# A change to a kernel

A Trainium2 kernel in Tile for eight cores. Each change is traced through the code before it is run; then its result is given, and at the end why.

## The inputs

From the reference program:

~~~python
D_MODEL = 1024
BATCH = 1
SEQ = 2048
DEPTH = 1
CHUNK = 64
SUB_CHUNK = 16
N_SUB = CHUNK // SUB_CHUNK
N_MEM = 256
M_HEADS = 4
M_DK = 128
M_DV = 128
M_QK = M_HEADS * M_DK
M_WIDTH = M_HEADS * M_DV
CONV_W = 4
G_HEADS = 4
G_DK = 64
G_DV = 128
G_QK = G_HEADS * G_DK
G_WIDTH = G_HEADS * G_DV
G_RANK = 16
G_TAU = 16.0
MIX_WIDTH = M_WIDTH + G_WIDTH
X_HEADS = 4
X_DH = D_MODEL // X_HEADS
D_FF = 4 * D_MODEL
ALPHA = (2.0 * DEPTH) ** 0.25
BETA = (8.0 * DEPTH) ** -0.25
LN_EPS = 1e-5
IN_SIZES = (M_QK, M_QK, M_WIDTH, M_WIDTH, M_HEADS, M_HEADS, G_QK, G_QK, G_WIDTH, G_WIDTH, G_RANK)
IN_COLS = sum(IN_SIZES)
IN_SPLITS = tuple(int(s) for s in np.cumsum(IN_SIZES)[:-1])
kernel_name = "hymba_mlstm_gla_deepnorm_memxattn"
_first_inputs = setup_float32
_narrow_inputs = setup_float32
~~~

The reference program's inputs, by name, type and shape, before any split over the cores:

~~~text
x: bfloat16 [1, 2048, 1024]
mem: bfloat16 [1, 256, 1024]
ln_in_g: bfloat16 [1024]
ln_in_b: bfloat16 [1024]
w_in: bfloat16 [1, 1024, 3608]
conv_w: bfloat16 [1, 4, 1024]
conv_b: bfloat16 [1, 1024]
m_i_bias: bfloat16 [1, 4]
m_f_bias: bfloat16 [1, 4]
m_norm_g: bfloat16 [1, 512]
g_lr_w: bfloat16 [1, 16, 256]
g_lr_b: bfloat16 [1, 256]
g_norm_g: bfloat16 [1, 512]
w_out: bfloat16 [1, 1024, 1024]
ln1_g: bfloat16 [1, 1024]
ln1_b: bfloat16 [1, 1024]
x_wq: bfloat16 [1, 1024, 1024]
x_wk: bfloat16 [1, 1024, 1024]
x_wv: bfloat16 [1, 1024, 1024]
x_wo: bfloat16 [1, 1024, 1024]
ln2_g: bfloat16 [1, 1024]
ln2_b: bfloat16 [1, 1024]
w_ff1: bfloat16 [1, 1024, 4096]
w_ff2: bfloat16 [1, 4096, 1024]
ln3_g: bfloat16 [1, 1024]
ln3_b: bfloat16 [1, 1024]
~~~

## The kernel

This version passes the check below. Parts that the changes do not touch are left out, as marked.

~~~python
import math
import ml_dtypes
import numpy as np
import concourse.bass as bass
from concourse import mybir
from concourse.libnrt import ArmIdentity, get_dma_mask_from_physical
BF = mybir.dt.bfloat16
F32 = mybir.dt.float32
AF = mybir.ActivationFunctionType
OP = mybir.AluOpType
AX = mybir.AxisListType
ALL8 = ("core_a", "core_b", "hbm")
ALPHA = 2.0 ** 0.25
EPS = 1e-5
LEVELS = (64, 32, 16, 8, 4, 2, 1)
FINE = (16, 8, 4, 2, 1, 0)
C_LV = 0
C_PREF = 7 * 128
C_SUF = 8 * 128
C_ONE = 9 * 128
C_ID = 10 * 128
C_CM = 11 * 128
C_SEL = 12 * 128
C_MSK = 16 * 128
C_END = 16 * 128 + 6 * 32
R_NEG = 0
R_BET = 9
R_HALO = 9 + 72
R_END = 9 + 72 + 8
def input_shard_spec():
    return {
        "x": (None, ALL8, None),
        "x_wk": (None, None, ALL8),
        "x_wv": (None, None, ALL8),
    }
# ... lines 36 to 38 left out
    tab = np.zeros((128, C_END), np.float32)
# ... lines 40 to 53 left out
    tt = np.arange(32)[None, :]
# ... lines 55 to 61 left out
def rank_table():
    tab = np.zeros((8, R_END), np.float32)
    for r in range(8):
        if r:
            tab[r, R_HALO + r - 1] = 1.0
        for q in range(8):
            tab[r, R_NEG + q] = 0.0 if q < r else -1e30
            for j in range(8):
                tab[r, R_BET + q * 8 + j] = 1.0 if q < j < r else 0.0
        for j in range(8):
            tab[r, R_BET + 64 + j] = 1.0 if j < r else 0.0
    return tab
def kernel(tc, ins, outs):
    nc = tc.nc
    out = outs[0]
    V, S, G, T = nc.vector, nc.scalar, nc.gpsimd, nc.tensor
# ... lines 78 to 80 left out
    PS = bass.MemoryType.PSUM
    groups = [list(range(8))]
    with tc.tile_pool(name="keep", bufs=1) as kp, tc.tile_pool(
        name="wts", bufs=7
    ) as wp, tc.tile_pool(name="ln", bufs=2) as lp, tc.tile_pool(
        name="ps", bufs=8, space=PS
    ) as pp, tc.manual_schedule(engines={mybir.EngineType.PE, mybir.EngineType.Pool}):
        def bank(dtype=F32):
            return pp.tile([128, 512 if dtype == F32 else 1024], dtype, tag="b", name="bk")
        def raw(i):
            return getattr(i, "ins", i)
        def dep(later, earlier, sync=True):
            cls = mybir.DependencyClass.Sync if sync else mybir.DependencyClass.NoSync
            tc.add_manual_dep(raw(later), raw(earlier).name, mybir.DependencyInfo(cls, mybir.DependencyReason.DATA), reason="pacing")
        wq_hist = []
        def paced(i):
            if len(wq_hist) >= 2:
                dep(i, wq_hist[-2])
            wq_hist.append(i)
            return i
        def wtile(src, cols=512, pool=None, eng=None):
            t = (pool or wp).tile([128, 4096 // cols, cols], BF, tag="w", name="w", bufs=7 if pool in (None, wp) else 3)
            paced((eng or nc.sync).dma_start(out=t[:], in_=src.rearrange("(a p) c -> p a c", p=128)))
            return t
        def wtile2(src, pool=None):
            return wtile(src, 1024, pool)
        cb = kp.tile([128, C_END], BF, name="cb")
        rt = kp.tile([128, R_END], F32, name="rt")
        idf = kp.tile([128, 128], F32, name="idf")
        vT = kp.tile([128, 88], F32, name="vT")
        eps = kp.tile([128, 8], F32, name="eps")
        hT = kp.tile([128, 8, 260], BF, name="hT")
        h1T = kp.tile([128, 8, 256], BF, name="h1T")
        kvall = kp.tile([128, 8, 512], BF, name="kvall")
        hall = kp.tile([128, 8, 24], BF, name="hall")
        scall = kp.tile([128, 8, 10], F32, name="scall")
        ident = cb[:, C_ID : C_ID + 128]
        V.memset(eps[:, 0:1], EPS)
        V.memset(eps[:, 1:2], EPS / (ALPHA * ALPHA))
        wrm = kp.tile([128, 512], BF, name="wrm")
        G.memset(wrm[:], 1.0)
        def warm(n):
            if n:
                p = bank()
                for _ in range(n):
                    T.matmul(p[:], wrm[:, 0:128], wrm[:], start=True, stop=True, skip_group_check=True)
        aggr = [None]
        rstd = [None]
        def ln_stats(halves, n, epscol, after=None):
            m = len(halves)
            st = lp.tile([128, m, 6], F32, tag="st%d" % m, name="st")
# ... lines 132 to 135 left out
            mv = lp.tile([128, 2], F32, tag="mv", name="mv")
            aggr[0] = V.bn_aggr(mv[:n], st[:n].rearrange("p a b -> p (a b)"))
            rs = lp.tile([128, 2], F32, tag="rs", name="rs")
# ... lines 139 to 142 left out
        def ln_norm(halves, epscol, after=None):
            mv, rs = ln_stats(halves, 128, epscol, after)
            xh = lp.tile([128, 1024], BF, tag="xh", name="xh")
            V.tensor_scalar(xh[:, 0:512], halves[0], mv[:, 0:1], rs[:, 0:1], OP.subtract, OP.mult)
            S.activation(xh[:, 512:1024], halves[1], AF.Identity, bias=rs[:, 1:2], scale=rs[:, 0:1])
            return xh
        def ln_T(xh, dst, off, gcol, tt, after=None):
            pts = [bank(BF), bank(BF)]
            sl = {0: 0, 1: 1, 2: 2, 3: 3, 4: 4, 5: 0, 6: 1, 7: 2}
# ... lines 152 to 163 left out
        with tc.tile_pool(name="mix", bufs=1) as mp:
            def share(tag, shape, name, dt=BF):
                return mp.tile(shape, dt, tag=tag, name=name)
            stall = mp.tile([128, 8, 772], BF, name="stall")
            xt = share("x", [128, 2, 1024], "x")
            x = xt[:]
            memt = mp.tile([128, 2, 1024], BF, name="mem")
            mem = memt[:]
            xin = ins["x"][0].rearrange("(a p) d -> p a d", p=128)
            cm = tc.collective(replica_groups=groups, shared_outs=[kvall[:], scall[:], stall[:], hall[:]], sems=4)
            cc = cm.__enter__()
            wi = ins["w_in"][0]
            nc.sync.dma_start(out=x[:, 0:1], in_=xin[:, 0:1, :])
            S.dma_start(out=x[:, 1:2], in_=xin[:, 1:2, :])
            vrow = mp.tile([128, 128], BF, name="vrow")
            vrow2 = mp.tile([128, 128], BF, name="vrow2")
# ... lines 180 to 186 left out
            wg = mp.tile([128, 8, 80], BF, name="wg")
# ... lines 188 to 191 left out
            glw = mp.tile([128, 256], BF, name="glw")
            G.dma_start(out=glw[0:16, :], in_=ins["g_lr_w"][0])
            G.dma_start(out=glw[16:17, :], in_=ins["g_lr_b"][:, :])
            gbias = mp.tile([128, 2], BF, name="gbias")
# ... lines 196 to 212 left out
            gbc = mp.tile([128, 1024], BF, name="gbc")
# ... lines 214 to 226 left out
            glrT = mp.tile([128, 256], BF, name="glrT")
            V.memset(glrT[0:32, :], 1.0)
            ones4 = mp.tile([128, 256], F32, name="ones4")
            V.memset(ones4[0:4, :], 1.0)
            sel4 = mp.tile([128, 128], F32, name="sel4")
            V.memset(sel4[0:4, :], 1.0)
            AT = mp.tile([128, 2, 2, 2, 128], BF, name="AT")
            vp = mp.tile([128, 2, 4, 130], BF, name="vp")
            Sg = mp.tile([128, 2, 256], BF, name="Sg")
            MXS = mp.tile([128, 256], BF, name="MXS")
# ... lines 237 to 242 left out
            for tt in range(2):
                mv, rs = ln_stats([x[:, tt, 0:512], x[:, tt, 512:1024]], 128, 0, after=aggr[0])
                xh = lp.tile([128, 1024], BF, tag="xh", name="xh")
# ... lines 246 to 252 left out
            if True:
                hsend = mp.tile([128, 24], BF, name="hsend")
                V.tensor_copy(hsend[:].rearrange("p (k t) -> p k t", k=8), hT[:, :, 257:260])
                inc = cc.remote_dma_broadcast_einops(hall[:], hsend[:], remote_sem=cc.sems[3], repeat="R p f -> S p R f")
                cc.wait_inc(cc.sems[3], inc, acquire=[hall[:]])
                G.memset(vp[:, :, :, 128:130], 1.0)
                G.memset(MXS[:], 0.0)
                G.memset(Sg[:], 0.0)
# ... lines 261 to 263 left out
                def projT(w, ci, dst, n0, n1, scale=None, act=False):
                    p = bank()
                    for k in range(8):
                        T.matmul(p[:, 0 : n1 - n0], w[:, k, ci * 128 : (ci + 1) * 128], hT[:, k, n0:n1], start=(k == 0), stop=(k == 7))
                    if act:
                        dep(S.activation(dst, p[:, 0 : n1 - n0], AF.Copy, scale=scale or 1.0), w9_exp, sync=False)
                    elif scale:
                        V.tensor_scalar(dst, p[:, 0 : n1 - n0], scale, None, OP.mult)
                    else:
                        V.tensor_copy(dst, p[:, 0 : n1 - n0])
                def projN(w, tt):
                    p = bank()
                    for k in range(8):
                        T.matmul(p[:], hT[:, k, 4 + tt * 128 : 132 + tt * 128], w[:, k, :], start=(k == 0), stop=(k == 7))
                    return p
                qk = share("t4", [128, 8, 256], "qk")
                def pre(w, c, keep):
                    p = bank()
                    for k in range(8):
                        T.matmul(p[:, 0:259], w[:, k, (c % 4) * 128 : (c % 4 + 1) * 128], hT[:, k, 1:260], start=(k == 0), stop=(k == 7))
                    if keep:
                        S.activation(u[:, c % 4, 1:260], p[:, 0:259], AF.Copy)
                        S.activation(acc[:, c, :], p[:, 0:256], AF.Identity, bias=vT[:, 32 + c : 33 + c], scale=vT[:, c : c + 1])
                    else:
                        i = S.activation(acc[:, c, :], p[:, 0:256], AF.Identity, bias=vT[:, 32 + c : 33 + c], scale=vT[:, c : c + 1])
                        dep(i, elast, sync=False)
                        taps(c, p[:, 0:259])
                def taps(c, src, after=None):
                    for j in range(1, 4):
                        i = V.scalar_tensor_tensor(acc[:, c, :], src[:, j : j + 256], vT[:, j * 8 + c : j * 8 + c + 1], acc[:, c, :], OP.mult, OP.add)
                        if after is not None:
                            dep(i, after, sync=False)
                def conv(c, dst):
                    i = S.activation(dst, acc[:, c, :], AF.Silu)
                    dep(i, elast, sync=False)
                def m_v(tt):
                    p = projN(w_mv, tt)
                    S.copy(vp[:, tt, :, 0:128], p[:].rearrange("p (h e) -> p h e", h=4))
# ... lines 302 to 308 left out
                hsel = mp.tile([128, 24, 8], F32, name="hsel")
                h3 = mp.tile([128, 24], F32, name="h3")
# ... lines 311 to 329 left out
                la = mp.tile([128, 2, 256], BF, name="la")
# ... lines 331 to 334 left out
                bb = mp.tile([128, 256], F32, name="bb")
                ccm = mp.tile([128, 256], F32, name="ccm")
                mm = mp.tile([128, 256], F32, name="mm")
# ... lines 338 to 341 left out
                dg8 = mp.tile([128, 8], F32, name="dg8")
# ... lines 343 to 348 left out
                sc = mp.tile([128, 10], F32, name="sc")
                V.tensor_copy(sc[:, 0:4], pr[:, 0:4])
                V.tensor_copy(sc[:, 6:10], pr[:, 4:8])
                cT = mp.tile([128, 2, 4], F32, name="cT")
                V.tensor_scalar(cT[:].rearrange("p a b -> p (a b)"), pr[:, 8:16], -0.5 * math.log(128.0), None, OP.add)
                kwt = mp.tile([128, 2, 4], F32, name="kwt")
                V.tensor_tensor(kwt[:], cT[:], sc[:, 6:10].unsqueeze(1).to_broadcast([128, 2, 4]), OP.subtract)
                S.activation(kwt[:], kwt[:], AF.Exp)
                E = share("E", [128, 2, 2, 10, 128], "E")
# ... lines 358 to 381 left out
                inc = cc.remote_dma_broadcast_einops(scall[:], sc[:], remote_sem=cc.sems[1], repeat="R p f -> S p R f")
                cc.wait_inc(cc.sems[1], inc, acquire=[scall[:]])
                T1 = mp.tile([128, 9, 6, 8], F32, name="T1")
                scv = scall[:, :, 0:6].rearrange("p j h -> p h j")
                betw = rt[:, R_BET : R_BET + 72].rearrange("p (r j) -> p r j", j=8)
                i = V.tensor_tensor(T1[:], scv.unsqueeze(1).to_broadcast([128, 9, 6, 8]), betw.unsqueeze(2).to_broadcast([128, 9, 6, 8]), OP.mult)
                A9 = mp.tile([128, 9, 6], F32, name="A9")
                V.tensor_reduce(A9[:].rearrange("p r h -> p (r h)"), T1[:].rearrange("p r h j -> p (r h) j"), AX.X, OP.add)
                V.tensor_tensor(A9[:, 0:8, 0:4], A9[:, 0:8, 0:4], scall[:, :, 0:4], OP.add)
                V.tensor_tensor(A9[:, 0:8, 0:4], A9[:, 0:8, 0:4], scall[:, :, 6:10], OP.add)
                V.tensor_tensor(A9[:], A9[:], rt[:, R_NEG : R_NEG + 9].unsqueeze(2).to_broadcast([128, 9, 6]), OP.add)
                m0 = mp.tile([128, 6], F32, name="m0")
                V.memset(m0[:], 0.0)
                V.tensor_reduce(m0[:, 0:4], A9[:, :, 0:4].rearrange("p r h -> p h r"), AX.X, OP.max)
                w9 = mp.tile([128, 9, 6], F32, name="w9")
                V.tensor_tensor(w9[:], A9[:], m0[:].unsqueeze(1).to_broadcast([128, 9, 6]), OP.subtract)
                w9_exp = S.activation(w9[:], w9[:], AF.Exp)
                Dw = mp.tile([128, 7, 6, 128], BF, name="Dw")
                def scale_diag(r):
                    G.tensor_tensor(Dw[:, r], ident.unsqueeze(1).to_broadcast([128, 6, 128]), w9[:, r, :].unsqueeze(2).to_broadcast([128, 6, 128]), OP.mult)
                for r in range(7):
                    scale_diag(r)
                qg = mp.tile([128, 2, 256], BF, name="qg")
                kg = mp.tile([128, 2, 256], BF, name="kg")
                for c in range(2):
                    projT(w_gqk, 2 + c, kg[:, c, :], 4, 260, act=True)
                gv = mp.tile([128, 2, 512], BF, name="gv")
                def g_v(tt):
                    p = projN(w_gv, tt)
                    return S.copy(gv[:, tt, :], p[:])
                g_v(0)
                m0d = mp.tile([128, 4], F32, name="m0d")
                m0c = mp.tile([128, 1], F32, name="m0c")
# ... lines 415 to 418 left out
                hi = mp.tile([128, 256], BF, name="hi")
# ... lines 420 to 425 left out
                nm = share("sii", [128, 256], "nm", F32)
                dep(V.scalar_tensor_tensor(nm[0:4, :], bb[0:4, :], -1.0, mx[0:4, :], OP.mult, OP.subtract), mxs_last, sync=False)
                W = mp.tile([128, 4, 384], BF, name="W")
                bq = share("x", [128, 2, 4, 256], "bq")
# ... lines 430 to 443 left out
                flo = mp.tile([128, 2, 4], F32, name="flo")
# ... lines 445 to 455 left out
                def g_o(tt):
                    p = projN(w_mo, tt)
                    return S.activation(gate[:, tt, 0:512], p[:], AF.Tanh, scale=0.5)
                gate = mp.tile([128, 2, 1024], BF, name="gate")
# ... lines 460 to 464 left out
                KL = KLf[:, 0:28].rearrange("p (i l) s -> p i l s", i=4)
                def k_l(i):
                    G.tensor_tensor(KL[:, i], Ev[:, i, 0:7, :], kgf[:, i].unsqueeze(1).to_broadcast([128, 7, 128]), OP.mult)
                k_l(0)
                k_l(2)
                def g_g(tt):
                    p = projN(w_gg, tt)
                    return S.activation(gate[:, tt, 512:1024], p[:], AF.Silu)
                st = mp.tile([128, 772], BF, name="stm")
                kw = share("t7", [128, 2, 4, 128], "kw")
                KS = mp.tile([128, 2, 2, 128], BF, name="KS")
                kgv = kg[:].rearrange("p c (t s) -> p c t s", t=2)
# ... lines 477 to 481 left out
                KSt = mp.tile([128, 2, 2, 128], BF, name="KSt")
# ... lines 483 to 497 left out
                for i in range(2):
                    p = bank()
                    for j in range(2):
                        h = 2 * i + j
                        for tt in range(2):
                            T.matmul(p[:, j * 129 : (j + 1) * 129], kw[:, tt, h, :], vp[:, tt, h, 0:129], start=(tt == 0), stop=(tt == 1))
                    (S.copy if i else V.tensor_copy)(st[:, i * 258 : (i + 1) * 258], p[:, 0:258])
                p = bank()
                for ct in range(2):
                    for par in range(2):
                        h = 2 * ct + par
                        for tt in range(2):
                            T.matmul(p[par * 64 : par * 64 + 64, ct * 128 : (ct + 1) * 128], KSt[:, ct, tt, par * 64 : par * 64 + 64], gv[:, tt, h * 128 : (h + 1) * 128], start=(tt == 0), stop=(tt == 1))
                st_last = V.tensor_copy(st[:, 516:772], p[:, 0:256])
                dep(w_o_dma, st_last)
                inc = cc.remote_dma_broadcast_einops(stall[:], st[:], remote_sem=cc.sems[2], repeat="R p f -> S p R f")
                cc.wait_inc(cc.sems[2], inc, acquire=[stall[:]])
                QLt = share("QL", [128, 4, 7, 128], "QL")
                QL = QLt[:]
                k_l(1)
                k_l(3)
# ... lines 519 to 522 left out
                def g_mul(tt):
                    V.tensor_scalar(gate[:, tt, 0:512], gate[:, tt, 0:512], 1.0, None, OP.add)
                    V.tensor_tensor(gate[:, tt, :], gate[:, tt, :], gm[:], OP.mult)
                QI = mp.tile([128, 2, 2, 128], BF, name="QI")
                QO = mp.tile([128, 2, 128], BF, name="QO")
                KO = mp.tile([128, 2, 128], BF, name="KO")
                AO = mp.tile([128, 2, 2, 128], BF, name="AO")
                for i in (0, 2, 1, 3):
                    V.tensor_tensor(QL[:, i], Ev[:, i, 0:7, :], qgf[:, i].unsqueeze(1).to_broadcast([128, 7, 128]), OP.mult)
                V.tensor_tensor(QI[:, :, 0, :], qgv[:, :, 0, :], E[:, :, 0, 7, :], OP.mult)
                V.tensor_tensor(QI[:, :, 1, :], qgv[:, :, 1, :], E[:, :, 1, 9, :], OP.mult)
                V.tensor_tensor(QO[:], qgv[:, :, 1, :], E[:, :, 1, 7, :], OP.mult)
                ks = V.tensor_tensor(KO[:], kgv[:, :, 0, :], E[:, :, 0, 8, :], OP.mult)
                dep(ks, mxs_last, sync=False)
                def gla(tt):
                    tb = lp.tile([128, 2, 6, 2, 32], BF, tag="tb", name="tb", bufs=2)
# ... lines 539 to 574 left out
                SW = share("t6", [128, 4, 384], "SW")
                def scores():
                    for h in range(4):
                        p = bank()
                        kT = qk[:, 4 + h, :]
                        T.matmul(p[:, 0:128], kT[:, 0:128], qk[:, h, 128:256], start=True, stop=True)
                        T.matmul(p[:, 128:256], kT[:, 0:128], qk[:, h, 0:128], start=True, stop=True)
                        T.matmul(p[:, 256:384], kT[:, 128:256], qk[:, h, 128:256], start=True, stop=True)
                        V.tensor_tensor(SW[:, h, :], p[:, 0:384], W[:, h, :], OP.mult)
                Cb = mp.tile([128, 4, 130], BF, name="Cb")
                def combine():
                    for i in range(2):
                        p = bank()
                        for j in range(2):
                            h = 2 * i + j
                            for r in range(7):
                                T.matmul(p[:, j * 129 : (j + 1) * 129], Dw[:, r, h, :], stall[:, r, h * 129 : (h + 1) * 129], start=(r == 0), stop=(r == 6))
                        (S.copy if i else V.tensor_copy)(Cb[:, 2 * i : 2 * i + 2, 0:129], p[:, 0:258].rearrange("p (h e) -> p h e", h=2))
                    p = bank()
                    for ct in range(2):
                        for r in range(7):
                            T.matmul(p[:, ct * 128 : (ct + 1) * 128], Dw[:, r, 4 + ct, :], stall[:, r, 516 + ct * 128 : 644 + ct * 128], start=(r == 0), stop=(r == 6))
                    for par in range(2):
                        rows = slice(par * 64, par * 64 + 64)
                        (S.copy if par else V.tensor_copy)(Sg[rows, :, par * 128 : (par + 1) * 128], p[rows, 0:256].rearrange("p (c e) -> p c e", c=2))
# ... lines 600 to 602 left out
                def outputs(tt):
                    y = lp.tile([128, 1024], BF, tag="y", name="y")
                    ys[tt] = y
                    ph = [bank(), bank()]
                    pgo = bank()
                    mt = lambda *a, first=False: T.matmul(*a, start=first, stop=False, skip_group_check=True)
                    po = [ph[h // 2][:, (h % 2) * 129 : (h % 2 + 1) * 129] for h in range(4)]
                    for h in range(4):
                        if tt == 0:
                            mt(po[h], SW[:, h, 128:256], vp[:, 0, h, 0:129], first=h % 2 == 0)
                        else:
                            mt(po[h], SW[:, h, 0:128], vp[:, 0, h, 0:129], first=h % 2 == 0)
                            mt(po[h], SW[:, h, 256:384], vp[:, 1, h, 0:129])
                    for h in range(4):
                        ct, par = h // 2, h % 2
                        o = pgo[:, h * 128 : (h + 1) * 128]
                        mt(o, AT[:, par, ct, tt, :], gv[:, tt, h * 128 : (h + 1) * 128], first=h == 0)
                        if tt == 1:
                            mt(o, AO[:, par, ct, :], gv[:, 0, h * 128 : (h + 1) * 128])
                    for h in range(4):
                        T.matmul(po[h], qb[:, h, tt * 128 : (tt + 1) * 128], Cb[:, h, 0:129], start=False, stop=h % 2 == 1, skip_group_check=True)
                    for h in range(4):
                        ct, par = h // 2, h % 2
                        T.matmul(pgo[:, h * 128 : (h + 1) * 128], QI[:, ct, tt, :], Sg[:, ct, par * 128 : (par + 1) * 128], start=False, stop=h == 3, skip_group_check=True)
                    return ph, pgo
                def head_norm(tt, ph, pgo, after=None):
                    y = ys[tt]
                    sm = lp.tile([128, 6, 8], F32, tag="sm", name="sm")
                    bs = lp.tile([128, 4, 6], F32, tag="bs", name="bs")
                    mvs = lp.tile([128, 4, 2], F32, tag="mvs", name="mvs")
                    jk = lp.tile([128, 128], BF, tag="jk", name="jk")
                    hp = [ph[h // 2][:, (h % 2) * 129 : (h % 2) * 129 + 128] for h in range(4)]
                    for i in range(2):
                        dv = ph[i][:, 0:258].rearrange("p (h e) -> p h e", h=2)[:, :, 128:129].rearrange("p h e -> p (h e)")
                        S.activation(sm[:, 0, 2 * i : 2 * i + 2], dv, AF.Abs)
                    for h in range(4):
                        V.bn_stats(bs[:, h], hp[h])
                    for h in range(4):
                        i = S.activation(jk[:], pgo[:, h * 128 : (h + 1) * 128], AF.Square, scale=128.0 ** -0.5, accum_out=sm[:, 2, 4 + h : 5 + h])
                        if after is not None:
                            dep(i, after, sync=False)
                    for h in range(4):
                        V.bn_aggr(mvs[:, h], bs[:, h])
                    V.tensor_tensor(sm[:, 0, 0:4], sm[:, 0, 0:4], flo[:, tt, :], OP.max)
                    V.scalar_tensor_tensor(sm[:, 1, 0:4], sm[:, 0, 0:4], EPS, sm[:, 0, 0:4], OP.mult, OP.mult)
                    V.tensor_tensor(sm[:, 2, 0:4], mvs[:, :, 1], sm[:, 1, 0:4], OP.add)
                    V.tensor_scalar(sm[:, 2, 4:8], sm[:, 2, 4:8], EPS, None, OP.add)
                    S.activation(sm[:, 3, :], sm[:, 2, :], AF.Ln)
                    yc = lp.tile([128, 4, 128], BF, tag="yc", name="yc")
                    for h in range(4):
                        V.scalar_tensor_tensor(yc[:, h], hp[h], mvs[:, h, 0:1], gate[:, tt, h * 128 : (h + 1) * 128], OP.subtract, OP.mult)
                    S.activation(sm[:, 4, :], sm[:, 3, :], AF.Exp, scale=-0.5)
                    V.tensor_tensor(y[:, 0:512].rearrange("p (h e) -> p h e", h=4), yc[:], sm[:, 4, 0:4].unsqueeze(2).to_broadcast([128, 4, 128]), OP.mult)
                    for h in (2, 3):
                        i = S.activation(y[:, 512 + h * 128 : 640 + h * 128], pgo[:, h * 128 : (h + 1) * 128], AF.Identity, scale=sm[:, 4, 4 + h : 5 + h])
                    for h in (0, 1):
                        V.scalar_tensor_tensor(y[:, 512 + h * 128 : 640 + h * 128], pgo[:, h * 128 : (h + 1) * 128], sm[:, 4, 4 + h : 5 + h], gate[:, tt, 512 + h * 128 : 640 + h * 128], OP.mult, OP.mult)
                    V.tensor_tensor(y[:, 768:1024], y[:, 768:1024], gate[:, tt, 768:1024], OP.mult)
                    return i
# ... lines 662 to 670 left out
                for a in range(2):
                    pt = bank(BF)
                    for k in range(8):
                        T.transpose(pt[:, k * 128 : (k + 1) * 128], mem[:, a, k * 128 : (k + 1) * 128], ident)
                    (V.tensor_copy if a else S.copy)(memT[:, :, a * 128 : (a + 1) * 128], pt[:].rearrange("p (k t) -> p k t", k=8))
                combine()
                o0 = outputs(0)
                o1 = outputs(1)
                hn0 = head_norm(0, *o0)
                def y_T(tt):
                    y = ys[tt]
                    for i in (0, 1):
                        pt = bank(BF)
                        for k in range(4):
                            T.transpose(pt[:, k * 128 : (k + 1) * 128], y[:, (4 * i + k) * 128 : (4 * i + k + 1) * 128], ident)
                        ptv = pt[:, 0:512].rearrange("p (k t) -> p k t", k=4)
                        (V.tensor_copy if tt and not i else S.copy)(yT[:, 4 * i : 4 * i + 4, tt * 128 : (tt + 1) * 128], ptv)
# ... lines 688 to 700 left out
                inc = cc.remote_dma_broadcast_einops(kvall[:], kvm[:], remote_sem=cc.sems[0], repeat="R p f -> S p R f")
                cc.wait_inc(cc.sems[0], inc, acquire=[kvall[:]])
            cm.__exit__(None, None, None)
            def proj_res(lhs, ws, res, roff, tt, between=None):
                zs = []
                for i in range(2):
                    p = bank()
                    for k in range(4):
                        T.matmul(p[:, k * 128 : (k + 1) * 128], res[:, 4 * i + k, roff + tt * 128 : roff + tt * 128 + 128], ident, start=(k == 0), stop=False, skip_group_check=True)
                    for k in range(8):
                        if i and between and k == 2:
                            between()
                        T.matmul(p[:], lhs[:, k, tt * 128 : (tt + 1) * 128], ws[i][:, k, :], start=False, stop=(k == 7), skip_group_check=True)
                    zs.append(p[:])
                return zs
# ... lines 716 to 718 left out
        with tc.tile_pool(name="att", bufs=1, reuse_waits="tile") as ap:
            h2T = ap.tile([128, 8, 256], BF, name="h2T")
            w_f1 += [wtile(ins["w_ff1"][0][:, i * 512 : (i + 1) * 512], pool=ap if i in (4, 5, 6) else wp) for i in range(4, 8)]
            w_f2 = [wtile2(ins["w_ff2"][0][i * 512 : (i + 1) * 512, :], pool=ap if i in (4, 5, 6) else wp) for i in range(8)]
            qx = ap.tile([128, 8, 256], BF, name="qx")
            oT = ap.tile([128, 8, 256], BF, name="oT")
            hid = ap.tile([128, 32, 256], BF, name="hid")
            og = [ap.tile([128, 8, 1024], BF, name=f"og{i}") for i in range(2)]
            g3 = ap.tile([128, 2048], BF, name="g3")
# ... lines 728 to 731 left out
            def a_q(tt, cs):
                ts_ = slice(tt * 128, tt * 128 + 128)
                for c in cs:
                    p = bank()
                    for k in range(8):
                        T.matmul(p[:, 0:128], w_q[c // 4][:, k, (c % 4) * 128 : (c % 4 + 1) * 128], h1T[:, k, ts_], start=(k == 0), stop=(k == 7))
                    if c % 2 == 0:
                        V.tensor_copy(qx[:, c, ts_], p[:, 0:128])
                    else:
                        S.copy(qx[:, c, ts_], p[:, 0:128])
            def a_s(tt, between=None):
                ts_ = slice(tt * 128, tt * 128 + 128)
                Pm = ap.tile([128, 4, 256], BF, name="Pm", tag="Pm", bufs=2)
                sx = ap.tile([128, 3, 4], F32, name="sx", tag="sx", bufs=2)
# ... lines 746 to 765 left out
            def a_t(tt):
                PT = ap.tile([128, 8, 128], BF, name="PT", tag="PT", bufs=2)
                for q in range(2):
                    pt = bank(BF)
                    for i in range(4):
                        h, m = 2 * q + i // 2, i % 2
                        T.transpose(pt[:, i * 128 : (i + 1) * 128], Ps[tt][:, h, m * 128 : (m + 1) * 128], ident)
                    (S.copy if q else V.tensor_copy)(PT[:, 4 * q : 4 * q + 4].rearrange("p a b -> p (a b)"), pt[:, 0:512])
                PTs[tt] = PT
            def a_v(tt):
                ts_ = slice(tt * 128, tt * 128 + 128)
                PT = PTs[tt]
# ... lines 778 to 788 left out
            def a_o(tt, between):
                return ln_norm(proj_res(oT, w_xo, h1T, 0, tt, between), 1, after=pm_last[0])
# ... lines 791 to 805 left out
            def ffn1(c, n0, n1):
                p = bank()
                for k in range(8):
                    T.matmul(p[:, 0 : n1 - n0], w_f1[c // 4][:, k, (c % 4) * 128 : (c % 4 + 1) * 128], h2T[:, k, n0:n1], start=(k == 0), stop=(k == 7))
                r = ap.tile([128, 256], BF, name="r", tag="r", bufs=3)
                S.activation(r[:, 0 : n1 - n0], p[:, 0 : n1 - n0], AF.Relu, scale=rsc)
                V.tensor_tensor(hid[:, c, n0:n1], r[:, 0 : n1 - n0], r[:, 0 : n1 - n0], OP.mult)
# ... lines 813 to 822 left out
            with tc.collective(replica_groups=groups, shared_outs=[og[0][:], og[1][:]], sems=6) as cc:
                for tt in range(2):
# ... lines 825 to 835 left out
                    of = ap.tile([128, 1024], BF, name="of", tag="of", bufs=2)
                    for q, (c0, c1) in enumerate(pieces[tt]):
                        z = zs[c0 // 256] if c1 - c0 == 256 else zb[c0 // 512]
                        if c1 <= 512:
                            zc = ap.tile([128, 512], F32, name="zc", tag="zc", bufs=2)
# ... lines 841 to 848 left out
                    for arm in tc.SwitchCoreId([mybir.EngineType.Pool], n=128):
# ... lines 850 to 863 left out
                        if me == 0:
                            for q, (c0, c1) in enumerate(pieces[tt]):
                                cc.wait_inc(cc.sems[2 * tt + q], total, acquire=[og[tt][:, :, c0:c1]])
                    nc.sync.dma_start(out=ov[tt][:, 0, :], in_=of[:])
                    for c0, c1 in pieces[tt]:
                        nc.sync.dma_start(out=ov[tt][:, 1:8, c0:c1], in_=og[tt][:, 1:8, c0:c1])
~~~

## The check

Each version is built for the chip and then run in the instruction-level simulator with its race detector on. The run must end, and the outputs must be finite and agree with the reference within bounds. A version can fail by a data race, a semaphore race, a deadlock, NaN or inf, wrong values, a read of memory that it has not written, or a refusal by the build. The simulator fills memory that was never written with NaN and refuses most reads of bytes that still belong to an earlier tile. Tile gives a tile its slot at its first write; tiles of one tag take their slots in the order in which the code first writes them, while other ready work may be reordered; a deadlock over slots is found when the kernel is built.

## Change 1, to the kernel above

~~~diff
--- before.py
+++ after.py
@@ -23,10 +23,10 @@
 C_SEL = 12 * 128
 C_MSK = 16 * 128
 C_END = 16 * 128 + 6 * 32
-R_NEG = 0
-R_BET = 9
-R_HALO = 9 + 72
-R_END = 9 + 72 + 8
+R_OWN = 0
+R_HALO = 8
+R_HM = 16
+R_END = 16 + 48
 def input_shard_spec():
     return {
         "x": (None, ALL8, None),
@@ -64,12 +64,10 @@
     for r in range(8):
         if r:
             tab[r, R_HALO + r - 1] = 1.0
-        for q in range(8):
-            tab[r, R_NEG + q] = 0.0 if q < r else -1e30
-            for j in range(8):
-                tab[r, R_BET + q * 8 + j] = 1.0 if q < j < r else 0.0
-        for j in range(8):
-            tab[r, R_BET + 64 + j] = 1.0 if j < r else 0.0
+        tab[r, R_OWN + r] = 1.0
+        for q in range(1, 8):
+            tab[r, R_HM + (r // 2) * 8 + q] = 1.0
+            tab[r, R_HM + (4 + r // 4) * 8 + q] = 1.0
     return tab
 def kernel(tc, ins, outs):
     nc = tc.nc
@@ -164,13 +162,17 @@
         with tc.tile_pool(name="mix", bufs=1) as mp:
             def share(tag, shape, name, dt=BF):
                 return mp.tile(shape, dt, tag=tag, name=name)
-            stall = mp.tile([128, 8, 772], BF, name="stall")
+            st1 = mp.tile([128, 8, 97], BF, name="st1")
+            rv1 = mp.tile([128, 8, 97], BF, name="rv1")
+            st2 = mp.tile([128, 8, 97], BF, name="st2")
+            rv2 = mp.tile([128, 8, 97], BF, name="rv2")
+            stf = mp.tile([128, 7, 97], F32, name="stf")
             xt = share("x", [128, 2, 1024], "x")
             x = xt[:]
             memt = mp.tile([128, 2, 1024], BF, name="mem")
             mem = memt[:]
             xin = ins["x"][0].rearrange("(a p) d -> p a d", p=128)
-            cm = tc.collective(replica_groups=groups, shared_outs=[kvall[:], scall[:], stall[:], hall[:]], sems=4)
+            cm = tc.collective(replica_groups=groups, shared_outs=[kvall[:], scall[:], rv1[:], rv2[:], hall[:]], sems=5)
             cc = cm.__enter__()
             wi = ins["w_in"][0]
             nc.sync.dma_start(out=x[:, 0:1], in_=xin[:, 0:1, :])
@@ -232,7 +234,6 @@
             V.memset(sel4[0:4, :], 1.0)
             AT = mp.tile([128, 2, 2, 2, 128], BF, name="AT")
             vp = mp.tile([128, 2, 4, 130], BF, name="vp")
-            Sg = mp.tile([128, 2, 256], BF, name="Sg")
             MXS = mp.tile([128, 256], BF, name="MXS")
             warm(9)
             ptv = bank(BF)
@@ -257,7 +258,7 @@
                 cc.wait_inc(cc.sems[3], inc, acquire=[hall[:]])
                 G.memset(vp[:, :, :, 128:130], 1.0)
                 G.memset(MXS[:], 0.0)
-                G.memset(Sg[:], 0.0)
+                G.memset(st2[:, 0], 0.0)
                 G.memset(AT[:], 0.0)
                 u = share("t6", [128, 4, 260], "u")
                 acc = share("QL", [128, 8, 256], "acc", F32)
@@ -266,7 +267,7 @@
                     for k in range(8):
                         T.matmul(p[:, 0 : n1 - n0], w[:, k, ci * 128 : (ci + 1) * 128], hT[:, k, n0:n1], start=(k == 0), stop=(k == 7))
                     if act:
-                        dep(S.activation(dst, p[:, 0 : n1 - n0], AF.Copy, scale=scale or 1.0), w9_exp, sync=False)
+                        S.activation(dst, p[:, 0 : n1 - n0], AF.Copy, scale=scale or 1.0)
                     elif scale:
                         V.tensor_scalar(dst, p[:, 0 : n1 - n0], scale, None, OP.mult)
                     else:
@@ -352,8 +353,6 @@
                 cT = mp.tile([128, 2, 4], F32, name="cT")
                 V.tensor_scalar(cT[:].rearrange("p a b -> p (a b)"), pr[:, 8:16], -0.5 * math.log(128.0), None, OP.add)
                 kwt = mp.tile([128, 2, 4], F32, name="kwt")
-                V.tensor_tensor(kwt[:], cT[:], sc[:, 6:10].unsqueeze(1).to_broadcast([128, 2, 4]), OP.subtract)
-                S.activation(kwt[:], kwt[:], AF.Exp)
                 E = share("E", [128, 2, 2, 10, 128], "E")
                 e2s = {}
                 for tt in (1, 0):
@@ -381,26 +380,29 @@
                         S.activation(E[:, ct, tt, 4:8, :].rearrange("p a b -> p (a b)"), e1[:], AF.Exp)
                 inc = cc.remote_dma_broadcast_einops(scall[:], sc[:], remote_sem=cc.sems[1], repeat="R p f -> S p R f")
                 cc.wait_inc(cc.sems[1], inc, acquire=[scall[:]])
-                T1 = mp.tile([128, 9, 6, 8], F32, name="T1")
-                scv = scall[:, :, 0:6].rearrange("p j h -> p h j")
-                betw = rt[:, R_BET : R_BET + 72].rearrange("p (r j) -> p r j", j=8)
-                i = V.tensor_tensor(T1[:], scv.unsqueeze(1).to_broadcast([128, 9, 6, 8]), betw.unsqueeze(2).to_broadcast([128, 9, 6, 8]), OP.mult)
-                A9 = mp.tile([128, 9, 6], F32, name="A9")
-                V.tensor_reduce(A9[:].rearrange("p r h -> p (r h)"), T1[:].rearrange("p r h j -> p (r h) j"), AX.X, OP.add)
-                V.tensor_tensor(A9[:, 0:8, 0:4], A9[:, 0:8, 0:4], scall[:, :, 0:4], OP.add)
-                V.tensor_tensor(A9[:, 0:8, 0:4], A9[:, 0:8, 0:4], scall[:, :, 6:10], OP.add)
-                V.tensor_tensor(A9[:], A9[:], rt[:, R_NEG : R_NEG + 9].unsqueeze(2).to_broadcast([128, 9, 6]), OP.add)
-                m0 = mp.tile([128, 6], F32, name="m0")
-                V.memset(m0[:], 0.0)
-                V.tensor_reduce(m0[:, 0:4], A9[:, :, 0:4].rearrange("p r h -> p h r"), AX.X, OP.max)
-                w9 = mp.tile([128, 9, 6], F32, name="w9")
-                V.tensor_tensor(w9[:], A9[:], m0[:].unsqueeze(1).to_broadcast([128, 9, 6]), OP.subtract)
-                w9_exp = S.activation(w9[:], w9[:], AF.Exp)
-                Dw = mp.tile([128, 7, 6, 128], BF, name="Dw")
-                def scale_diag(r):
-                    G.tensor_tensor(Dw[:, r], ident.unsqueeze(1).to_broadcast([128, 6, 128]), w9[:, r, :].unsqueeze(2).to_broadcast([128, 6, 128]), OP.mult)
-                for r in range(7):
-                    scale_diag(r)
+                mall = mp.tile([128, 4, 9], F32, name="mall")
+                V.memset(mall[:], 0.0)
+                for h in range(4):
+                    V.tensor_tensor_scan(mall[:, h, 1:9], scall[:, :, 6 + h], scall[:, :, h], 0.0, OP.max, OP.add)
+                msel = mp.tile([128, 4, 8], F32, name="msel")
+                V.tensor_tensor(msel[:], mall[:, :, 0:8], rt[:, R_OWN : R_OWN + 8].unsqueeze(1).to_broadcast([128, 4, 8]), OP.mult)
+                m0 = mp.tile([128, 4], F32, name="m0")
+                m0_i = V.tensor_reduce(m0[:], msel[:], AX.X, OP.add)
+                mown = mp.tile([128, 4], F32, name="mown")
+                lall = mp.tile([128, 6, 8], F32, name="lall")
+                asel = mp.tile([128, 2, 8], F32, name="asel")
+                def rank_decays():
+                    V.tensor_tensor(mown[:], m0[:], sc[:, 6:10], OP.max)
+                    V.tensor_tensor(kwt[:], cT[:], mown[:].unsqueeze(1).to_broadcast([128, 2, 4]), OP.subtract)
+                    i = S.activation(kwt[:], kwt[:], AF.Exp)
+                    V.tensor_tensor(lall[:, 0:4], mall[:, :, 0:8], scall[:, :, 6:10].rearrange("p q h -> p h q"), OP.max)
+                    V.tensor_tensor(lall[:, 0:4], mall[:, :, 0:8], lall[:, 0:4], OP.subtract)
+                    V.tensor_copy(lall[:, 4:6], scall[:, :, 4:6].rearrange("p q h -> p h q"))
+                    i = S.activation(lall[:], lall[:], AF.Exp)
+                    V.tensor_tensor(lall[:], lall[:], rt[:, R_HM : R_HM + 48].rearrange("p (h q) -> p h q", h=6), OP.mult)
+                    V.tensor_reduce(asel[:, 0], lall[:, 0:4].rearrange("p h q -> p q h"), AX.X, OP.add)
+                    V.tensor_reduce(asel[:, 1], lall[:, 4:6].rearrange("p h q -> p q h"), AX.X, OP.add)
+                    return i
                 qg = mp.tile([128, 2, 256], BF, name="qg")
                 kg = mp.tile([128, 2, 256], BF, name="kg")
                 for c in range(2):
@@ -425,6 +427,7 @@
                 mxs_last = V.tensor_tensor(MXS[64:68, :], r1[0:4, :], hi[0:4, :], OP.subtract)
                 nm = share("sii", [128, 256], "nm", F32)
                 dep(V.scalar_tensor_tensor(nm[0:4, :], bb[0:4, :], -1.0, mx[0:4, :], OP.mult, OP.subtract), mxs_last, sync=False)
+                decay_exp = rank_decays()
                 W = mp.tile([128, 4, 384], BF, name="W")
                 bq = share("x", [128, 2, 4, 256], "bq")
                 bet = bq[:, 0]
@@ -465,12 +468,11 @@
                 KL = KLf[:, 0:28].rearrange("p (i l) s -> p i l s", i=4)
                 def k_l(i):
                     G.tensor_tensor(KL[:, i], Ev[:, i, 0:7, :], kgf[:, i].unsqueeze(1).to_broadcast([128, 7, 128]), OP.mult)
-                k_l(0)
-                k_l(2)
+                for i in (0, 2, 1, 3):
+                    k_l(i)
                 def g_g(tt):
                     p = projN(w_gg, tt)
                     return S.activation(gate[:, tt, 512:1024], p[:], AF.Silu)
-                st = mp.tile([128, 772], BF, name="stm")
                 kw = share("t7", [128, 2, 4, 128], "kw")
                 KS = mp.tile([128, 2, 2, 128], BF, name="KS")
                 kgv = kg[:].rearrange("p c (t s) -> p c t s", t=2)
@@ -500,22 +502,30 @@
                     for j in range(2):
                         h = 2 * i + j
                         for tt in range(2):
-                            T.matmul(p[:, j * 129 : (j + 1) * 129], kw[:, tt, h, :], vp[:, tt, h, 0:129], start=(tt == 0), stop=(tt == 1))
-                    (S.copy if i else V.tensor_copy)(st[:, i * 258 : (i + 1) * 258], p[:, 0:258])
+                            T.matmul(p[:, j * 130 : (j + 1) * 130], kw[:, tt, h, :], vp[:, tt, h, :], start=(tt == 0), stop=(tt == 1))
+                    (S.copy if i else V.tensor_copy)(st1[:, 4 * i : 4 * i + 4, 0:65], p[:, 0:260].rearrange("p (j c) -> p j c", j=4))
                 p = bank()
                 for ct in range(2):
                     for par in range(2):
                         h = 2 * ct + par
                         for tt in range(2):
                             T.matmul(p[par * 64 : par * 64 + 64, ct * 128 : (ct + 1) * 128], KSt[:, ct, tt, par * 64 : par * 64 + 64], gv[:, tt, h * 128 : (h + 1) * 128], start=(tt == 0), stop=(tt == 1))
-                st_last = V.tensor_copy(st[:, 516:772], p[:, 0:256])
-                dep(w_o_dma, st_last)
-                inc = cc.remote_dma_broadcast_einops(stall[:], st[:], remote_sem=cc.sems[2], repeat="R p f -> S p R f")
-                cc.wait_inc(cc.sems[2], inc, acquire=[stall[:]])
+                st_last = V.tensor_copy(st1[:, :, 65:97], p[:, 0:256].rearrange("p (j c) -> p j c", j=8))
+                inc = cc.remote_dma_broadcast_einops(rv1[:], st1[:], remote_sem=cc.sems[2], rearrange="R P S F -> S P R F")
+                cc.wait_inc(cc.sems[2], inc, acquire=[rv1[:]])
+                prev = rv1[:, 0]
+                for q in range(1, 7):
+                    for i, (c0, c1) in enumerate(((0, 65), (65, 97))):
+                        V.scalar_tensor_tensor(stf[:, q, c0:c1], prev[:, c0:c1], asel[:, i, q : q + 1], rv1[:, q, c0:c1], OP.mult, OP.add)
+                    prev = stf[:, q]
+                S.copy(st2[:, 1], rv1[:, 0])
+                S.copy(st2[:, 2:6], stf[:, 1:5])
+                scan_last = V.tensor_copy(st2[:, 6:8], stf[:, 5:7])
+                inc = cc.remote_dma_broadcast_einops(rv2[:], st2[:], remote_sem=cc.sems[4], rearrange="R P S F -> S P R F")
+                cc.wait_inc(cc.sems[4], inc, acquire=[rv2[:]])
+                dep(w_o_dma, scan_last)
                 QLt = share("QL", [128, 4, 7, 128], "QL")
                 QL = QLt[:]
-                k_l(1)
-                k_l(3)
                 g_g(0)
                 gm = share("t1", [128, 1024], "gm")
                 dep(V.tensor_scalar(gm[:, 0:512], gbc[:, 0:512], 0.5 / ALPHA, None, OP.mult), st_last, sync=False)
@@ -581,22 +591,6 @@
                         T.matmul(p[:, 128:256], kT[:, 0:128], qk[:, h, 0:128], start=True, stop=True)
                         T.matmul(p[:, 256:384], kT[:, 128:256], qk[:, h, 128:256], start=True, stop=True)
                         V.tensor_tensor(SW[:, h, :], p[:, 0:384], W[:, h, :], OP.mult)
-                Cb = mp.tile([128, 4, 130], BF, name="Cb")
-                def combine():
-                    for i in range(2):
-                        p = bank()
-                        for j in range(2):
-                            h = 2 * i + j
-                            for r in range(7):
-                                T.matmul(p[:, j * 129 : (j + 1) * 129], Dw[:, r, h, :], stall[:, r, h * 129 : (h + 1) * 129], start=(r == 0), stop=(r == 6))
-                        (S.copy if i else V.tensor_copy)(Cb[:, 2 * i : 2 * i + 2, 0:129], p[:, 0:258].rearrange("p (h e) -> p h e", h=2))
-                    p = bank()
-                    for ct in range(2):
-                        for r in range(7):
-                            T.matmul(p[:, ct * 128 : (ct + 1) * 128], Dw[:, r, 4 + ct, :], stall[:, r, 516 + ct * 128 : 644 + ct * 128], start=(r == 0), stop=(r == 6))
-                    for par in range(2):
-                        rows = slice(par * 64, par * 64 + 64)
-                        (S.copy if par else V.tensor_copy)(Sg[rows, :, par * 128 : (par + 1) * 128], p[rows, 0:256].rearrange("p (c e) -> p c e", c=2))
                 ys = {}
                 yTf = share("E", [128, 2, 2, 10, 128], "yT")
                 yT = yTf[:].rearrange("p a b c d -> p (a b c d)")[:, 0:2048].rearrange("p (k t) -> p k t", k=8)
@@ -606,13 +600,13 @@
                     ph = [bank(), bank()]
                     pgo = bank()
                     mt = lambda *a, first=False: T.matmul(*a, start=first, stop=False, skip_group_check=True)
-                    po = [ph[h // 2][:, (h % 2) * 129 : (h % 2 + 1) * 129] for h in range(4)]
+                    po = [ph[h // 2][:, (h % 2) * 130 : (h % 2 + 1) * 130] for h in range(4)]
                     for h in range(4):
                         if tt == 0:
-                            mt(po[h], SW[:, h, 128:256], vp[:, 0, h, 0:129], first=h % 2 == 0)
+                            mt(po[h], SW[:, h, 128:256], vp[:, 0, h, :], first=h % 2 == 0)
                         else:
-                            mt(po[h], SW[:, h, 0:128], vp[:, 0, h, 0:129], first=h % 2 == 0)
-                            mt(po[h], SW[:, h, 256:384], vp[:, 1, h, 0:129])
+                            mt(po[h], SW[:, h, 0:128], vp[:, 0, h, :], first=h % 2 == 0)
+                            mt(po[h], SW[:, h, 256:384], vp[:, 1, h, :])
                     for h in range(4):
                         ct, par = h // 2, h % 2
                         o = pgo[:, h * 128 : (h + 1) * 128]
@@ -620,10 +614,11 @@
                         if tt == 1:
                             mt(o, AO[:, par, ct, :], gv[:, 0, h * 128 : (h + 1) * 128])
                     for h in range(4):
-                        T.matmul(po[h], qb[:, h, tt * 128 : (tt + 1) * 128], Cb[:, h, 0:129], start=False, stop=h % 2 == 1, skip_group_check=True)
+                        T.matmul(po[h], qb[:, h, tt * 128 : (tt + 1) * 128], rv2[:, 2 * h : 2 * h + 2, 0:65], start=False, stop=h % 2 == 1, skip_group_check=True)
                     for h in range(4):
                         ct, par = h // 2, h % 2
-                        T.matmul(pgo[:, h * 128 : (h + 1) * 128], QI[:, ct, tt, :], Sg[:, ct, par * 128 : (par + 1) * 128], start=False, stop=h == 3, skip_group_check=True)
+                        rows = slice(par * 64, par * 64 + 64)
+                        T.matmul(pgo[:, h * 128 : (h + 1) * 128], QI[rows, ct, tt, :], rv2[rows, 4 * ct : 4 * ct + 4, 65:97], start=False, stop=h == 3, skip_group_check=True)
                     return ph, pgo
                 def head_norm(tt, ph, pgo, after=None):
                     y = ys[tt]
@@ -631,9 +626,9 @@
                     bs = lp.tile([128, 4, 6], F32, tag="bs", name="bs")
                     mvs = lp.tile([128, 4, 2], F32, tag="mvs", name="mvs")
                     jk = lp.tile([128, 128], BF, tag="jk", name="jk")
-                    hp = [ph[h // 2][:, (h % 2) * 129 : (h % 2) * 129 + 128] for h in range(4)]
+                    hp = [ph[h // 2][:, (h % 2) * 130 : (h % 2) * 130 + 128] for h in range(4)]
                     for i in range(2):
-                        dv = ph[i][:, 0:258].rearrange("p (h e) -> p h e", h=2)[:, :, 128:129].rearrange("p h e -> p (h e)")
+                        dv = ph[i][:, 0:260].rearrange("p (h e) -> p h e", h=2)[:, :, 128:129].rearrange("p h e -> p (h e)")
                         S.activation(sm[:, 0, 2 * i : 2 * i + 2], dv, AF.Abs)
                     for h in range(4):
                         V.bn_stats(bs[:, h], hp[h])
@@ -673,7 +668,6 @@
                     for k in range(8):
                         T.transpose(pt[:, k * 128 : (k + 1) * 128], mem[:, a, k * 128 : (k + 1) * 128], ident)
                     (V.tensor_copy if a else S.copy)(memT[:, :, a * 128 : (a + 1) * 128], pt[:].rearrange("p (k t) -> p k t", k=8))
-                combine()
                 o0 = outputs(0)
                 o1 = outputs(1)
                 hn0 = head_norm(0, *o0)
~~~

### Trace

1. Hunks in order.
 - Constants and `rank_table`: `R_OWN` 0..8, `R_HALO` 8..16, `R_HM` 16..64, so `R_END` = 64.
 - Tiles: `stall` goes; `st1`, `rv1`, `st2`, `rv2`, `stf` come; `shared_outs` and `sems=5` change.
 - `Sg` and its memset go; `st2[:, 0]` is zeroed.
 - `projT` loses its dep on `w9_exp`; `kwt` is computed later.
 - `T1`/`A9`/`w9`/`Dw` are replaced by a scan into `mall`, `m0`, and `rank_decays`.
 - All four `k_l` calls come together, and the `stm` tile goes.
 - State matmuls use 130 columns; two exchanges on `sems[2]` and `sems[4]` with a scan between; `w_o_dma` depends on `scan_last`.
 - `Cb`/`combine` go; `outputs` reads `rv2`, with `QI[rows]` for GLA.
 - `head_norm` uses stride 130.

2. Table. Own: rank r has a one at r. `R_HM` has rows r//2 (a head, 0..3) and 4 + r//4 (a ct, 4..5) set for q = 1..7. The last index is 16 + 5*8 + 7 = 63, inside `R_END`. The halo entry r-1 lies in 8..14 for r = 1..7. Printed code has no remaining reader of `R_NEG` or `R_BET`. The lines loading `rt` are left out, but its width follows `R_END`.

3. Is the running maximum right? `V.tensor_tensor_scan(mall[:, h, 1:9], scall[:, :, 6 + h], scall[:, :, h], 0.0, OP.max, OP.add)` gives m[q+1] = max(m[q], c_q) + F_q, with m[0] = 0 from the memset. For rank 2 this is max(F0+F1, c0+F0+F1, c1+F1). The old `A9` rows 8, 0 and 1 gave the same three terms. Rank 0 gives 0 both ways, and for rank 7 the recursion expands to the old eight terms. `msel` then picks entry r, and every `mall` entry is finite.

4. Does the local state have the matching scale? `kwt` = exp(cT - max(m0, c_own)). The factor in `lall[:, 0:4]` is exp(m_q - max(m_q, c_q)), so C[q+1] = a_q*C[q] + local_q at stabilizer m[q+1]. Exponents in `lall[:, 0:4]` are at most zero. GLA takes `scall[:, :, 4:6]`, the same log decay that the old sums used. The mask leaves one head row and one ct row per rank, so each add-reduction returns a selected factor. `rank_decays()` runs before `kw` is allocated, so the later `kwt` write precedes the printed position of its consumers. Line 415's use of `m0` is left out; `m0d` has four columns, which fits the new width.

5. Slice layout. For i = 1, `p[:, 0:260]` split by j = 4 fills `st1` slots 4..7, which is slot 2h + half. `vp` columns 128 and 129 are both written by `G.memset(vp[:, :, :, 128:130], 1.0)`, so the new column 129 is finite. GLA's 256 columns split into eight runs of 32, slot 4*ct + column//32. Rank 0 gets head 0 half 0 and ct 0; rank 5 gets head 2 half 1 and ct 1; rank 7 gets head 3 half 1 and ct 1. These are the rows that r//2 and r//4 select.

6. The scan by hand. At q = 1, `stf[1]` = a1*rv1[0] + rv1[1]. At q = 4 the previous is `stf[3]`. At q = 6 the result is the state after rank 6. `st2[0]` is zero, `st2[1]` is rv1[0], slots 2..5 take stf 1..4 and slots 6..7 take stf 5..6. Thus slot S is the state entering rank S. All eight slots have a writer, and `stf[0]` has no reader.

7. Could the exchanges meet each other's counts? Used indices are 3, 1, 2, 4 and 0, each once, under `sems=5`. The first sends `st1` to `rv1` and the second sends `st2` to `rv2`, so no buffer is reused in flight. `"R P S F -> S P R F"` places sender R's slice S at receiver S's slot R. `acquire=[rv1[:]]` stands before the scan and `acquire=[rv2[:]]` before `outputs`.

8. Does `dep(w_o_dma, scan_last)` close a cycle? The scan needs every core's `st1`, made by matmuls that precede `g_g(0)` on the ordered PE. Nothing printed in that path reads the output weight. Pool's send of `st2` waits on Vector and Scalar copies, which need `rv1` only, and the `k_l` work now sits before that send. No printed edge returns. Removing `w9_exp` removes only a NoSync ordering.

9. Space falls: `stall` alone is 8*772*2 = 12352 bytes per partition, while the five new tiles take 4*1552 + 2716 = 8924, and `Dw`, `Cb` and `stm` go as well.

10. mLSTM outputs. `po[h]` covers 0:130 or 130:260 of a 512-column bank. The moving operand `rv2[:, 2 * h : 2 * h + 2, 0:65]` is 2 by 65 = 130 columns at full K = 128. It is a three-level pattern against a flat output with the same element count; the Trainium skill does not refuse that. `head_norm` reads column 128 of each 130 and norms over 0:128, which matches.

11. GLA outputs. The old line used all 128 rows of `QI` against `Sg`, whose other 64 rows were zero. The new one is `T.matmul(pgo[:, h * 128 : (h + 1) * 128], QI[rows, ct, tt, :], rv2[rows, 4 * ct : 4 * ct + 4, 65:97], start=False, ...)`. The arithmetic holds: 4*32 = 128 columns, the stationary is [64,128], and both operands start at row 0 or 64.

12. Are two of these ordered against each other? h = 0 uses rows 0..63 (row tile 0), h = 1 rows 64..127 (row tile 64), h = 2 rows 0..63, h = 3 rows 64..127. All four write `pgo`, one bank, on all 128 output partitions, at columns 0, 128, 256 and 384. The PSUM page of the Trainium skill says that different row tiles may not access one bank at the same time, that software must keep them apart, and that disjoint columns do not help; the error was measured at four or more fp32 columns per matmul. Here there are 128.

13. Does queue order close it? The TensorE page of the Trainium skill says that matmuls on different row groups overlap, starting about 4 ns apart; in-order completion does not separate their writes. Both are TensorE instructions, between which Tile gives queue order only, and that is not enough across row tiles. Nothing sits between h = 0 and h = 1: the loop body is a single matmul and no dep or semaphore is added. The zero-padded `Sg` used to keep every write at full K, and that separation goes with it. This happens in both `outputs(0)` and `outputs(1)`.

14. The column-tiled state matmuls (`p[par * 64 : par * 64 + 64, ...]`) use full K and disjoint partitions, so they do not share this problem. The rows that `gla` uses are left out and carry no weight here.

15. Weighing: the algebra, slots, semaphores and space all close. What remains open is the pair of adjacent row-tiled matmuls into one `pgo` bank, present on every schedule because PE order is fixed. The expected failure is a PSUM bank conflict; the doubt is whether the checker models row-tile concurrency.

Verdict before the run: it fails with a data race (chance of passing: 40 in 100).

### Result

The version failed with a data race.

~~~text
concourse.bass_interp.WorkerRaceCondition: Worker process crashed during simulation: 1 (exit code 1), 3 (exit code 1), 5 (exit code 1), 6 (exit code 1), 7 (exit code 1), 8 (exit code 1)
Worker 1 raised bass_rust.PsumBankConflict: PSUM bank conflict (core 0): PE WRITE(bk_1133) and the earlier PE WRITE(bk_1133) both use PSUM bank 4, partitions 0-31, and nothing orders them: the earlier instruction is PE instruction #1059 and engine PE is only synchronized with PE instructions through #1001. PSUM collision: two Tensor Engine matmuls from different row tiles (stationary operands at SBUF partitions 0 and 64, tiling mode 64x128) write the same PSUM bank quadrant (partitions 0-127 and 0-127) without ordering. The PE array runs different row tiles of one tiling mode concurrently; on  [cut]
Prior Instruction I-1146 :  PE Matmult out=[dt.float32@bk_1133_set:[[512, 128], [1, 128]]] in=[dt.bfloat16@rv2_128_set+65:[[776, 64], [97, 4], [1, 32]], dt.bfloat16@QI_785_set:[[512, 64], [1, 128]]] start_tensor_calc=False stop_tensor_calc=False tile_size=(64, 128) tile_position=(0, 0) ldweights=False  layer=timed_kernel
Current Instruction I-1147 :  PE Matmult out=[dt.float32@bk_1133_set+128:[[512, 128], [1, 128]]] in=[dt.bfloat16@rv2_128_set+49729:[[776, 64], [97, 4], [1, 32]], dt.bfloat16@QI_785_set+32768:[[512, 64], [1, 128]]] start_tensor_calc=False stop_tensor_calc=False tile_size=(64, 128) tile_position=(64, 0) ldweights=False  layer=timed_kernel
Prior Instruction Traceback:
File "kernel.py", line 671, in kernel
o0 = outputs(0)
File "kernel.py", line 621, in outputs
T.matmul(pgo[:, h * 128 : (h + 1) * 128], QI[rows, ct, tt, :], rv2[rows, 4 * ct : 4 * ct + 4, 65:97], start=False, stop=h == 3, skip_group_check=True)
~~~

## Trying a fix

Steps 12 and 13 found it. `bk_1133` is `pgo` in `outputs(0)`: I-1146 is h = 0 at tile position (0, 0), I-1147 is h = 1 at (64, 0). Zero-padding `Sg` from `rv2` restores full K without an extra bank; the message is cut after its explanation.

~~~diff
--- before.py
+++ after.py
@@ -235,4 +235,5 @@
             AT = mp.tile([128, 2, 2, 2, 128], BF, name="AT")
             vp = mp.tile([128, 2, 4, 130], BF, name="vp")
+            Sg = mp.tile([128, 2, 256], BF, name="Sg")
             MXS = mp.tile([128, 256], BF, name="MXS")
             warm(9)
@@ -260,4 +261,5 @@
                 G.memset(MXS[:], 0.0)
                 G.memset(st2[:, 0], 0.0)
+                G.memset(Sg[:], 0.0)
                 G.memset(AT[:], 0.0)
                 u = share("t6", [128, 4, 260], "u")
@@ -618,6 +620,5 @@
                     for h in range(4):
                         ct, par = h // 2, h % 2
-                        rows = slice(par * 64, par * 64 + 64)
-                        T.matmul(pgo[:, h * 128 : (h + 1) * 128], QI[rows, ct, tt, :], rv2[rows, 4 * ct : 4 * ct + 4, 65:97], start=False, stop=h == 3, skip_group_check=True)
+                        T.matmul(pgo[:, h * 128 : (h + 1) * 128], QI[:, ct, tt, :], Sg[:, ct, par * 128 : (par + 1) * 128], start=False, stop=h == 3, skip_group_check=True)
                     return ph, pgo
                 def head_norm(tt, ph, pgo, after=None):
@@ -669,4 +670,7 @@
                         T.transpose(pt[:, k * 128 : (k + 1) * 128], mem[:, a, k * 128 : (k + 1) * 128], ident)
                     (V.tensor_copy if a else S.copy)(memT[:, :, a * 128 : (a + 1) * 128], pt[:].rearrange("p (k t) -> p k t", k=8))
+                for par in range(2):
+                    rows = slice(par * 64, par * 64 + 64)
+                    (S.copy if par else V.tensor_copy)(Sg[rows, :, par * 128 : (par + 1) * 128].rearrange("p c (j e) -> p c j e", j=4), rv2[rows, :, 65:97].rearrange("p (c j) e -> p c j e", c=2))
                 o0 = outputs(0)
                 o1 = outputs(1)
~~~

All four GLA state matmuls in both `outputs` calls use K = 128, so no pair of row tiles remains there. Each half of `Sg` keeps zeros opposite its copied rows, and the values stay bf16. The tile adds 1024 bytes per partition, less than step 9 freed. The risks are the four-level copy patterns and a later fault in values or in the exchanges that this stop hid; the copies wait for `rv2` through its acquire. Chance of passing: 83 in 100.

The patched version passed the check.

The pass confirms that full K with the zero-padded `Sg` removes the conflict in both `outputs(0)` and `outputs(1)`, and that the four-level copies build and give right values, in the simulator only, as the patched version was not run on a chip. It cures the fault. It gives up the direct GLA read of `rv2`, for two copies per core and 1024 bytes per partition. The printed code shows no second place to mend.

## Why change 1 failed

The deciding rule is the one that the message states and that the PSUM page of the Trainium skill gives: different row tiles must not write one bank quadrant at the same time, disjoint columns included. Before the change, all 128 rows of `QI` met all 128 rows of `Sg`, 64 of them zero, so each matmul used every row of the array and queue order was enough.

A run on the chip would be harmed too: the page reports measured error 1004 at four or more fp32 columns per matmul.

The trace in hindsight. Steps 11 to 13 decided it, and they hold.

One clause of step 8 is false: the copies into `st2` do not need `rv1` only, since all but `S.copy(st2[:, 1], rv1[:, 0])` read `stf`, which the scan makes from `rv1` and from `asel`. `asel` is computed earlier, in `rank_decays()`, so the conclusion of step 8 stands.

The result settles the doubt of step 15: the checker does model concurrent row tiles. The pass of the patched version bears out, in the simulator, the scan and slice algebra of steps 3 to 6, the counts of step 7, the absence of a cycle in step 8 and the three-level moving operand of step 10, which the mLSTM matmuls keep. Step 8 rested partly on left-out consumers. Step 13's remark on `outputs(1)` follows from the same lines but was not seen to fail, since the failing run stopped in `outputs(0)`.

To carry over. When a change puts matmuls of one tiling mode on different row tiles, as when a zero-padded operand of 128 rows is cut to slices of 64, check whether two of them write the same PSUM bank and quadrant with no wait or explicit drain between them; disjoint columns and PE queue order do not separate them.
